# A change to a kernel

A Trainium2 kernel in raw Bass. Each change is traced through the code before it is run; then its result is given, and at the end why.

## The inputs

From the reference program:

~~~python
D_MODEL = 1024
BATCH = 1
SEQ = 256
DEPTH = 2
GRID_W = 64
N_META = 16
HEAD_DIM = 64
N_Q_HEADS = D_MODEL // HEAD_DIM
N_KV_HEADS = 4
GROUP = N_Q_HEADS // N_KV_HEADS
QKV_WIDTH = (N_Q_HEADS + 2 * N_KV_HEADS) * HEAD_DIM
Q_BLOCK = 128
ROPE_AXIS = HEAD_DIM // 2
ROPE_THETA = 10000.0
D_RNN = D_MODEL
N_RG_BLOCKS = 4
RG_BW = D_RNN // N_RG_BLOCKS
CONV_W = 4
CONV_LEFT = 2
RG_C = 8.0
D_FF = 2816
N_ATTN = (DEPTH + 1) // 2
N_REC = DEPTH // 2
NORM_EPS = 1e-6
kernel_name = "hybrid_gqa_rglru_macaron_encoder"
_drawn_inputs = setup_inputs
def setup_inputs(seed: int = 0) -> dict:
    key = jax.random.key(seed)
    ks = jax.random.split(key, 20)
    nrm = lambda k, shape, fan_in: jax.random.normal(k, shape, jnp.float32) * (fan_in ** -0.5)
    a0 = jax.random.uniform(ks[14], (N_REC, 2, D_RNN), jnp.float32, 0.9, 0.999)
    return {
        "x": jax.random.normal(ks[0], (BATCH, SEQ, D_MODEL), jnp.float32),
        "meta_tokens": jax.random.normal(ks[1], (N_META, D_MODEL), jnp.float32),
        "norm_gains": 1.0 + 0.05 * jax.random.normal(ks[2], (DEPTH, 6, D_MODEL), jnp.float32),
        "ffn_w_in": nrm(ks[3], (DEPTH, 2, D_MODEL, 2 * D_FF), D_MODEL),
        "ffn_w_out": nrm(ks[4], (DEPTH, 2, D_FF, D_MODEL), D_FF),
        "attn_w_qkv": nrm(ks[5], (N_ATTN, D_MODEL, QKV_WIDTH), D_MODEL),
        "attn_q_gain": 1.0 + 0.05 * jax.random.normal(ks[6], (N_ATTN, HEAD_DIM), jnp.float32),
        "attn_k_gain": 1.0 + 0.05 * jax.random.normal(ks[7], (N_ATTN, HEAD_DIM), jnp.float32),
        "attn_w_o": nrm(ks[8], (N_ATTN, N_Q_HEADS * HEAD_DIM, D_MODEL), N_Q_HEADS * HEAD_DIM),
        "rec_w_in": nrm(ks[9], (N_REC, D_MODEL, 2 * D_RNN), D_MODEL),
        "rec_conv_w": nrm(ks[10], (N_REC, CONV_W, D_RNN), CONV_W),
        "rec_conv_b": 0.01 * jax.random.normal(ks[11], (N_REC, D_RNN), jnp.float32),
        "rec_gate_w": nrm(ks[12], (N_REC, 2, 2, N_RG_BLOCKS, RG_BW, RG_BW), RG_BW),
        "rec_gate_b": 0.01 * jax.random.normal(ks[13], (N_REC, 2, 2, D_RNN), jnp.float32),
        "rec_lambda": jnp.log(a0) - jnp.log1p(-a0),
        "rec_w_out": nrm(ks[15], (N_REC, D_RNN, D_MODEL), D_RNN),
    }
def setup_inputs(seed=0):
    import zlib
    import numpy as np
    out = dict(_drawn_inputs(seed))
    spreads = {}
    factors = {'rec_conv_b': 4.296, 'rec_gate_b': 34.252}
    for name, (base, spread) in spreads.items():
        noise = np.random.default_rng([zlib.crc32(name.encode()), seed]).standard_normal(out[name].shape)
        drawn = base * np.exp(spread * noise) if base else spread * noise
        out[name] = __import__('jax').numpy.asarray(drawn.astype(out[name].dtype))
    for name, factor in factors.items():
        out[name] = (out[name] * factor).astype(out[name].dtype)
    return out
~~~

## The kernel

This version passes the check below. Parts that the changes do not touch are left out, as marked.

~~~python
from contextlib import ExitStack
import numpy as np
import concourse.bass as bass
from concourse import mybir
ALU = mybir.AluOpType
ACT = mybir.ActivationFunctionType
F32 = mybir.dt.float32
F32R = mybir.dt.float32r
AX_X = mybir.AxisListType.X
P = 128
D = 1024
KC = D // P
SEQ = 256
META = 16
L = SEQ + META
FF = 2816
FC = FF // P
# ... lines 18 to 24 left out
CONVW = 4
CONVL = 2
NB = 4
# ... lines 28 to 31 left out
WEIGHT_SLOTS = 4
UNIT_TILES = 16
# ... lines 34 to 44 left out
U_FFN = [0, U_WO + 4, U_WO + 4 + FFN_UNITS, 0]
U_REC = U_FFN[2] + FFN_UNITS
REC_ORDER = ["x0", "x1", "x2", "x3", "g0", "g1", "e0", "e1", "g2", "g3", "e2", "e3"]
U_ROUT = U_REC + len(REC_ORDER)
U_FFN[3] = U_ROUT + 4
LAST_K = (4, 4, 4, 4, 4, 2)
U_LAST = U_FFN[3] + FFN_IN_UNITS
UNITS = U_LAST + 2 * len(LAST_K)
# ... lines 53 to 58 stand in the diff
VB = 90
C_ID, C_ONES, C_BONES, C_ROT, C_COS, C_SIN = 0, P, P + 1, P + 3, 2 * P + 3, 2 * P + 3 + L
C_N = 2 * P + 3 + 2 * L
NPROJ = 6
# ... lines 63 to 114 left out
def build(nc, x, meta, gains, ffn_in, ffn_out, w_qkv, q_gain, k_gain, w_o, rec_in, conv_w, conv_b,
          gate_w, gate_b, lam, rec_out, consts, out):
    ctx = ExitStack()
    with ctx:
        def sb(name, shape, dt=F32):
            return ctx.enter_context(nc.sbuf_tensor(name, shape, dt))
        def sem(name):
            return ctx.enter_context(nc.semaphore(name))
        h = sb("h", [P, KC, L])
        with nc.sbuf_tensor("rout_x", [P, 2, KC * L], F32) as rout_x:
            pass
        xh, xl = sb("xh", [P, KC, L], F32R), sb("xl", [P, KC, L], F32R)
        raw = sb("raw", [P, WEIGHT_SLOTS, UNIT_TILES * P])
# ... lines 128 to 133 left out
        vec_b = sb("vec_b", [P, VB])
        with nc.sbuf_tensor("split_room", [P, 4, L], F32), nc.sbuf_tensor("split_b", [P, 2, 2, L], F32R) as split_b:
            pass
        tmp = sb("tmp", [P, 8, L])
        pad = sb("pad", [P, 2, L + 4])
        sqb = sb("sqb", [P, 2, L])
        acc = sb("acc", [P, L])
# ... lines 141 to 144 left out
        root = sb("root", [P, L])
# ... lines 146 to 161 left out
        with nc.sbuf_tensor("split_a", [P, 2, 2, L], F32R) as split_a:
            pass
        prow = sb("prow", [P, 4, L])
        with nc.sbuf_tensor("ah", [P, FC, L], F32R) as ah, nc.sbuf_tensor("al", [P, FC, L], F32R) as al:
            pass
        with nc.sbuf_tensor("tok_in", [P, 3, D], F32) as tok_in, nc.sbuf_tensor("vrow", [96, 2, P], F32) as vrow:
            pass
        with nc.sbuf_tensor("qt", [P, QT_N, L], F32) as qt, nc.sbuf_tensor("kd", [P, NKV, L], F32) as kd, \
                nc.sbuf_tensor("vt", [KT, 3, NKV * HD], F32) as vt, nc.sbuf_tensor("pt", [KT, 2, 2, 2, 3, L], F32) as pt:
            pass
        with nc.sbuf_tensor("xc", [P, NB, 2, L], F32) as xc, nc.sbuf_tensor("gr", [P, BLOCKS_HELD, 2, 2, L], F32) as gr, \
                nc.sbuf_tensor("gi", [P, BLOCKS_HELD, 2, 2, L], F32) as gi, nc.sbuf_tensor("gw", [P, BLOCKS_HELD, 2, 2, L], F32) as gw:
# ... lines 174 to 203 left out
                return (a, slice(0, 2 * P)), (a - META, slice(2 * P, L))
            return ((a, slice(0, L)),)
        h_tok, y_tok = (v[:, :, :].rearrange("p c l -> p (c l)")[:, 0:2 * D].rearrange("p (t c) -> p t c", t=2) for v in (mg, tmp))
# ... lines 207 to 212 stand in the diff
        s_rope = sem("rotary_tables_landed")
        s_xin = sem("tokens_landed")
        quarter_landed = [sem(f"first_unit_quarter{i}_landed") for i in range(2)]
        landed = [sem(f"landed{i}") for i in range(WEIGHT_SLOTS)]
        wh_ready, w_ready, out_unit_used = sem("wh_ready"), sem("w_ready"), sem("out_unit_used")
        vecs_t, x_trans = sem("vecs_transposed"), sem("x_transposed")
        lam_a, lam_v = sem("lambda_act"), sem("lambda_dve")
        h_ready, xh_ready, x_ready = sem("h_ready"), sem("xh_ready"), sem("x_ready")
        hsq_ready, hacc_step, pre_sum, pre_root, rc_ready, r_spread, r_ready = (sem(n) for n in (
            "hsq_ready", "hacc_step", "pre_sum", "pre_root", "rc_ready", "r_spread", "r_ready"))
        gu_done, gate_scaled, silu_done, up_scaled, a_full, ah_ready, a_ready = (sem(n) for n in (
            "gu_done", "gate_scaled", "silu_done", "up_scaled", "a_full", "ah_ready", "a_ready"))
        proj_done, sq_ready, mg_ready, acc_step, post_sum, post_root, h_scaled, hacc_set, root_inverted, h_restored = (sem(n) for n in (
            "proj_done", "sq_ready", "mg_ready", "acc_step", "post_sum", "post_root", "h_scaled", "hacc_set", "root_inverted", "h_restored"))
        qk_done, q_squared, q_gained, q_sum, q_step, q_root, q_rot, q_partner, q_cos, q_sin, q_roped, q_spread, q_final = (sem(n) for n in (
            "qk_done", "q_squared", "q_gained", "q_sum", "q_step", "q_root", "q_rot", "q_partner", "q_cos", "q_sin", "q_roped", "q_spread", "q_final"))
        v_done, rsq_ready, v_ready, k_dup = (sem(n) for n in ("v_done", "rsq_ready", "v_ready", "k_dup"))
        s_done, nmax_ready, p_exp, p_inv, p_norm, t_done, pt_ready, pv_done, oh_ready, o_ready = (sem(n) for n in (
            "s_done", "nmax_ready", "p_exp", "p_inv", "p_norm", "t_done", "pt_ready", "pv_done", "oh_ready", "o_ready"))
        xr_done, pad_zero, xr_scaled, conv_step = (sem(n) for n in ("xr_done", "pad_zero", "xr_scaled", "conv_step"))
        rout_landed = [sem(f"rout_landed{i}") for i in range(4)]
        g_done, sig_done, exp_done, tanh_done, rec_step, root_done, ix_done, b_done, scan_done, ysum_done = (sem(n) for n in (
            "g_done", "sig_done", "exp_done", "tanh_done", "rec_step", "root_done", "ix_done", "b_done", "scan_done", "ysum_done"))
        rout_rounded, rout_split, rout_used, y_rounded, y_split = (sem(n) for n in (
            "rout_rounded", "rout_split", "rout_used", "y_rounded", "y_split"))
        e_done, e_scaled, gelu_done, y_full = (sem(n) for n in ("e_done", "e_scaled", "gelu_done", "y_full"))
        s_out, s_gain = sem("out_stored"), sem("last_gain_landed")
        h_turned, h_turned_copied = sem("h_turned"), sem("h_turned_copied")
        last_unit_used, y_done, y_squared, y_sum, y_root, y_gained = (sem(n) for n in (
            "last_unit_used", "y_done", "y_squared", "y_sum", "y_root", "y_gained"))
        y_factor, out_ready = sem("y_factor"), [sem("out_ready0"), sem("out_ready1")]
        vec_ready = sem("vec_ready")
        mg_rounded, mg_split, first_rounded, first_split = (sem(n) for n in ("first_mg_rounded", "first_mg_split", "first_h_rounded", "first_h_split"))
        norm_q_sum, norm_q_root, norm_q_ready, shift_ready, rest_doubled = (sem(n) for n in (
            "norm_q_sum", "norm_q_root", "norm_q_ready", "shift_ready", "rest_doubled"))
        s_vin, wh_half, w_half = (sem(n) for n in ("norm_gains_landed", "wh_half", "w_half"))
# ... lines 249 to 259 left out
        ROUT_W = (raw[:, ROUT_SLOTS[0], :], raw[:, ROUT_SLOTS[1], :], rout_x[:, 0, 0:UNIT_TILES * P], rout_x[:, 1, 0:UNIT_TILES * P])
        ROUT_BANKS = (2, 3, 4, 5)
        def rout_dst(c):
            o = (L - META) * (c // 4)
            return bank[ROUT_BANKS[c % 4]][:, o:o + L - META]
        FFN_OF_PROJ = {0: 0, 2: 1, 3: 2, 5: 3}
        X_OF_FFN = (0, 2, 3, 5)
# ... lines 267 to 270 left out
        PROJ_T0 = [META if n >= 4 else 0 for n in range(NPROJ)]
        FFN_T0 = [0, 0, 0, META]
        ACC = 9
# ... lines 274 to 280 left out
                     "e0": bank[4:6], "e1": bank[0:2], "e2": bank[4:6], "e3": bank[0:2]}
        GATE_BANKS = (bank[6], bank[7], bank[2], bank[3])
# ... lines 283 to 288 stand in the diff
        def y_parts(n):
            hi, lo = (ah[:, 0:2], ah[:, 2:4]) if n == 0 else (split_a[:, 0], split_a[:, 1])
            return hi[:, :, PROJ_T0[4]:L], lo[:, :, PROJ_T0[4]:L]
        block = ctx.enter_context(nc.Block())
        @block.sync
        def _(sp):
            def load(u, it, kn, src):
                if u >= WEIGHT_SLOTS:
                    sp.wait_ge(w_ready, u - WEIGHT_SLOTS + 1 + WEIGHT_SLOTS * it)
                dst = raw[:, slot(u), 0:kn * 256].rearrange("p (k c) -> p k c", k=kn)
                sp.dma_start(dst, src).then_inc(landed[slot(u)], 16)
            def ffn(n):
                u0 = U_FFN[n]
                vin = ffn_in[n // 2, n % 2].rearrange("(k p) c -> p k c", p=P)
                vout = ffn_out[n // 2, n % 2].rearrange("(k p) c -> p k c", p=P)
                def pair(u, it, col):
# ... lines 305 to 313 stand in the diff
                    pair(u0, 0, 0)
                    pair(u0 + 2, 0, 256)
                if n == 0:
                    vectors()
                with sp.Fori(0, 4) as it:
                    pair(u0 + 4, it, 512 * it + 512)
                    pair(u0 + 6, it, 512 * it + 768)
                pair(u0 + 20, 0, 2560)
# ... lines 322 to 324 left out
                with sp.Fori(0, 4) as it:
                    k0 = 0
                    for j, kn in enumerate(OUT_K):
                        load(u0 + FFN_IN_UNITS + j, it, kn, vout[:, k0:k0 + kn, bass.ds(256 * it, 256)])
                        k0 += kn
            def last_out(vout):
                sp.wait_ge(gu_done, 3 * FC + 1)
                sp.dma_start(last_gain, gains[1, 5:6, :].broadcast_to([P, D])).then_inc(s_gain, 16)
                for half in range(2):
                    for j, kn in enumerate(LAST_K):
                        u = U_LAST + len(LAST_K) * half + j
                        sp.wait_ge(w_ready, u - WEIGHT_SLOTS + 1)
                        dst = raw[:, slot(u), 0:kn * 512].rearrange("p (k c) -> p k c", k=kn)
                        sp.dma_start(dst, vout[:, 4 * j:4 * j + kn, 512 * half:512 * half + 512]).then_inc(landed[slot(u)], 16)
            def vectors():
                sp.dma_start(vrow[V_CONVW:V_CONVB, 1, :], conv_w.rearrange("j (c p) -> (j c) p", p=P)).then_inc(s_vec, 16)
                sp.dma_start(vrow[V_CONVB:V_GATEB, 1, :], conv_b.rearrange("(c p) -> c p", p=P)).then_inc(s_vec, 16)
                sp.dma_start(vrow[V_GATEB:V_LAM, 1, :], gate_b.rearrange("d g (c p) -> (d g c) p", p=P)).then_inc(s_vec, 16)
                sp.dma_start(vrow[V_LAM:V_QG, 1, :], lam.rearrange("d (c p) -> (d c) p", p=P)).then_inc(s_vec, 16)
                for row, gain in ((V_QG, q_gain), (V_KG, k_gain)):
                    sp.dma_start(vrow[row:row + 1, 1, :].rearrange("a (n p) -> a n p", n=2),
                                 gain.rearrange("(a b p) -> a b p", a=1, b=1).broadcast_to([1, 2, HD])).then_inc(s_vec, 16)
                sp.dma_start(cst[:, C_ROT:C_N], consts[:, C_ROT:C_N]).then_inc(s_rope, 16)
            sp.dma_start(tok_in[META:TT, 0, :], x[0:TT - META, :]).then_inc(s_xin, 16)
            sp.dma_start(tok_in[0:TT, 1, :], x[TT - META:2 * TT - META, :]).then_inc(s_xin, 16)
            sp.dma_start(tok_in[0:L - 2 * TT, 2, :], x[2 * TT - META:SEQ, :]).then_inc(s_xin, 16)
# ... lines 351 to 360 left out
            for j, what in enumerate(REC_ORDER):
                n, u = int(what[1]), U_REC + j
                sp.wait_ge(w_ready, u - WEIGHT_SLOTS + 1)
                if what[0] == "g":
                    dst = raw[:, slot(u), :].rearrange("p (g k c) -> p g k c", g=4, k=2)
                    for g in range(4):
                        sp.dma_start(dst[:, g], gate_w[g // 2, g % 2, n].rearrange("(k p) c -> p k c", p=P)).then_inc(landed[slot(u)], 16)
                else:
                    c0 = (D if what[0] == "x" else 0) + 256 * n
                    dst = raw[:, slot(u), :].rearrange("p (k c) -> p k c", k=KC)
                    sp.dma_start(dst, v[:, :, c0:c0 + 256]).then_inc(landed[slot(u)], 16)
            v = rec_out.rearrange("(k p) c -> p k c", p=P)
            vin = ffn_in[1, 1].rearrange("(k p) c -> p k c", p=P)
            def out_weights(j):
                sp.dma_start(ROUT_W[j].rearrange("p (k c) -> p k c", k=2), v[:, 2 * j:2 * j + 2, :]).then_inc(rout_landed[j], 16)
            def next_input(j, col):
                u = U_FFN[3] + j
                sp.dma_start(raw[:, slot(u), :].rearrange("p (k c) -> p k c", k=KC), vin[:, :, col:col + 256]).then_inc(landed[slot(u)], 16)
            sp.wait_ge(g_done, 8 * 3)
            out_weights(0)
            sp.wait_ge(g_done, 8 * 4)
            out_weights(1)
            sp.wait_ge(w_ready, U_REC + REC_ORDER.index("e2") + 1)
            next_input(2, 256)
            sp.wait_ge(w_ready, U_REC + REC_ORDER.index("e3") + 1)
            next_input(3, FF + 256)
            sp.wait_ge(rout_split, 1)
            next_input(0, 0)
            sp.wait_ge(e_done, KC)
            out_weights(2)
            out_weights(3)
            sp.wait_ge(rout_split, 2)
            next_input(1, FF)
            ffn(3)
            for t in range(2):
                for half in range(2):
                    cols = slice(D // 2 * half, D // 2 * (half + 1))
                    sp.wait_ge(out_ready[t], half + 1)
                    sp.dma_start(out[t * P:(t + 1) * P, cols], h_tok[:, t, cols]).then_inc(s_out, 16)
            sp.wait_ge(s_out, 16 * 4)
        @block.tensor
        def _(pe):
# ... lines 403 to 424 left out
            def chunk(tiles, k, norm, t0, done=None):
# ... lines 426 to 430 left out
                if done is not None and k == KC - 1:
                    pe.wait_ge(x_ready, ready)
                    for dst, u, tile in tiles:
                        product(dst, u, tile, xh[:, k, t0:L], xl[:, k, t0:L], False, True).then_inc(done, 1)
# ... lines 435 to 439 left out
                pe.wait_ge(x_ready, ready)
                return [pe.matmul(dst, wh[:, slot(u), tile * P:(tile + 1) * P], xl[:, k, t0:L], start=False, stop=k == KC - 1)
                        for dst, u, tile in tiles]
            def first_tiles(tiles):
                ready = {0: (w_half, 1), 2: (w_half, 2), 4: (w_ready, 1)}
                for half in range(2):
# ... lines 446 to 454 left out
                    for k in ks:
                        pe.wait_ge(x_ready, k + 1)
# ... lines 457 to 476 left out
            def ffn(n):
                u0, f0, x0, t0, pj = U_FFN[n], n * FC, X_OF_FFN[n] * KC, FFN_T0[n], X_OF_FFN[n]
# ... lines 479 to 552 left out
                def group(g, it, banks, check):
                    k0 = 0
# ... lines 555 to 806 left out
            def exact(dst, w, x, first, last):
                n = x.shape[-1] // 2
                for half in range(2):
                    cols = slice(half * n, half * n + n)
                    done = pe.matmul(dst[:, cols], w, x[:, cols], start=first and half == 0, stop=last, skip_group_check=True)
# ... lines 812 to 914 left out
        def _(act):
# ... lines 916 to 920 left out
            def x_high(n, c):
# ... lines 922 to 924 left out
                act.activation(xh[:, c, t0:L], h[:, c, t0:L], ACT.Copy, scale=vec_a[:, g:g + 1]).then_inc(xh_ready, 1)
            def h_square(n, c):
                t0 = PROJ_T0[n - 1] if n else 0
                act.activation(tmp[:, c, t0:L], h[:, c, t0:L], ACT.Square).then_inc(hsq_ready, 1)
            def mg_first(pj):
                t0, g = PROJ_T0[pj], GAIN(*PRE_GAIN[pj + 1], 0)
                act.wait_ge(mg_ready, 8 * pj + 1)
                act.activation(mg_hi[:, t0:L], mg[:, 0, t0:L], ACT.Copy, scale=vec_a[:, g:g + 1]).then_inc(mg_rounded, 1)
            def make_x(n):
                t0, g = PROJ_T0[n - 1], GAIN(*PRE_GAIN[n], 0)
                act.wait_ge(h_scaled, 8 * (n - 1) + 1)
                act.activation(first_hi[:, t0:L], h[:, 0, t0:L], ACT.Copy, scale=vec_a[:, g:g + 1]).then_inc(first_rounded, 1)
# ... lines 937 to 941 left out
            def split_half(u, i):
                act.wait_ge(landed[slot(u)], landed_at[u])
                cols = slice(i * KC * P, (i + 1) * KC * P)
                return act.activation(wh[:, slot(u), cols], raw[:, slot(u), cols], ACT.Copy)
            def root_of_h(n):
                act.wait_ge(pre_sum, n + 1)
                act.activation(rc_pre[:, :], SUM_PRE[0:KT, SC:SC + 3], ACT.Sqrt, bias=0.0 if n else EPS).then_inc(pre_root, 1)
            def square_tile(pj, m, b, it=0):
# ... lines 950 to 953 left out
                act.wait_ge(acc_step, ACC * pj + m + 1 + 2 * it)
                act.activation(sqb[:, m % 2, t0:L], bank[b][:, t0:L], ACT.Square).then_inc(sq_ready, 1)
                if isinstance(it, int):
                    act.activation(mg[:, m, t0:L], bank[b][:, t0:L], ACT.Copy, scale=gains_of[:, g:g + 1]).then_inc(mg_ready, 1)
                else:
                    act.activation(mg[:, bass.ds(2 * it + m, 1), t0:L].rearrange("p a l -> p (a l)"), bank[b][:, t0:L],
                                   ACT.Copy, scale=gains_of[:, bass.ds(2 * it + g, 1)]).then_inc(mg_ready, 1)
            def root_of_projection(pj):
                a = PROJ_T0[pj]
                act.wait_ge(post_sum, pj + 1)
                if pj:
                    act.wait_ge(h_restored, 8 * pj)
                act.activation(root[:, a:L], SUM_POST[:, a:L], ACT.Sqrt, bias=EPS).then_inc(post_root, 1)
                act.wait_ge(post_root, pj + 1)
                act.wait_ge(pre_sum, pj + 1)
                act.activation(hacc[:, a:L], root[:, a:L], ACT.Square, scale=EPS_SCALE).then_inc(hacc_set, 1)
# ... lines 970 to 975 left out
            def lambda_exponents():
                act.wait_ge(vec_ready, 3)
                act.activation(small[:, 0, :], vec_b[:, V_LAM:V_QG], ACT.Abs).then_inc(lam_a, 1)
                act.wait_ge(lam_a, 1)
                act.activation(small[:, 1, :], small[:, 0, :], ACT.Exp, scale=-1.0).then_inc(lam_a, 1)
            def ffn(n, after):
                u0, f0, t0, pj = U_FFN[n], n * FC, FFN_T0[n], X_OF_FFN[n]
# ... lines 983 to 1046 left out
                def next_unit(g, j, it, freed):
                    if g < 3:
                        high(u0 + FFN_IN_UNITS + 4 * g + j + 4, it, OUT_K[j], freed)
                    elif after:
                        high(u0 + FFN_UNITS + j, 0, KC, freed)
# ... lines 1052 to 1059 left out
            def copy_h(i):
                t, half = divmod(i, 2)
                act.wait_ge(h_turned, i + 1)
                act.wait_ge(root_inverted, 5)
                act.activation(h_tok[:, t, 512 * half:512 * half + 512], bank[6][:, :], ACT.Copy, scale=root_tok[:, t:t + 1]).then_inc(h_turned_copied, 1)
            def last_out():
# ... lines 1066 to 1068 left out
                def squares(half, t):
# ... lines 1070 to 1072 left out
                    act.activation(junk, last_bank(half, t)[:, :], ACT.Square, accum_out=ysq[:, t, half:half + 1]).then_inc(y_squared, 1)
# ... lines 1074 to 1078 left out
                for t in range(2):
                    squares(1, t)
                    act.wait_ge(y_sum, t + 1)
                    act.wait_ge(y_squared, 3 + t)
# ... lines 1083 to 1092 stand in the diff
            def attention():
                def squared(t):
                    act.wait_ge(qk_done, t + 1)
# ... lines 1096 to 1098 left out
                    for a, cols in row_parts(t) if t >= KT_N else ((t % 2 * L, slice(0, L)),):
                        last = act.activation(qs_row[:, a:a + cols.stop - cols.start], qk_bank(t)[:, cols], ACT.Square)
# ... lines 1101 to 1106 left out
                    act.activation(qp[:, t % 2, :], qk_bank(t)[:, 0:L], ACT.Copy, scale=qg[:, g:g + 1]).then_inc(q_gained, 1)
                def partners(t):
                    act.wait_ge(q_gained, t + 1)
                    act.wait_ge(q_roped, t - 1)
                    for a in range(0, P, HD):
                        for b, c in ((a, a + HD // 2), (a + HD // 2, a)):
                            last = act.activation(pad[b:b + HD // 2, t % 2, 0:L], qp[c:c + HD // 2, t % 2, :], ACT.Copy)
                    last.then_inc(q_partner, 1)
                def root(t):
# ... lines 1116 to 1121 left out
                    act.activation(v, v, ACT.Sqrt, bias=EPS).then_inc(q_root, 1)
# ... lines 1123 to 1155 left out
                def exponents(s):
# ... lines 1157 to 1159 left out
                    for e, a in enumerate(range(first_tile(s), first_tile(s + 1))):
                        act.activation(prow[:, 2 * (s % 2) + e, :], SCORE[s % 2][:, e, 0:L], ACT.Exp,
                                       scale=hq[:, factor_column(a):factor_column(a) + 1], bias=shift[:, a:a + 1],
# ... lines 1163 to 1187 left out
                        exponents(s + 2)
                high(U_WO + 3, 0)
                load_table(ACT.Sqrt)
# ... lines 1191 to 1196 stand in the diff
                    act.activation(conv_parts(n)[0], xc[:, n], ACT.Copy).then_inc(xc_rounded, 1)
                def gates(n, part=range(8)):
                    if n >= BLOCKS_HELD:
                        act.wait_ge(scan_done, 4 * (n - BLOCKS_HELD) + 4)
                    for o in (8 * n + i for i in part):
# ... lines 1202 to 1205 left out
                        act.activation(dst, GATE_BANKS[o % 4][:, 0:L], ACT.Sigmoid, bias=vec_b[:, v:v + 1]).then_inc(sig_done, 1)
                def tangents(n):
# ... lines 1208 to 1210 left out
                    for d in range(2):
                        for i in range(2):
                            act.activation(gw[:, n % BLOCKS_HELD, d, i, :], gr[:, n % BLOCKS_HELD, d, i, :], ACT.Tanh,
                                           scale=c4[:, d, 2 * n + i:2 * n + i + 1]).then_inc(tanh_done, 1)
                def exponents(n):
                    for d in range(2):
                        for i in range(2):
                            v = gr[:, n % BLOCKS_HELD, d, i, :]
                            act.activation(v, v, ACT.Exp, scale=c8[:, d, 2 * n + i:2 * n + i + 1]).then_inc(exp_done, 1)
# ... lines 1220 to 1224 left out
                def gelu(n):
                    act.wait_ge(e_scaled, 2 * n + 2)
                    v = mg[:, 2 * n:2 * n + 2, PROJ_T0[4]:L]
# ... lines 1228 to 1231 left out
                def y_high(n):
                    act.wait_ge(y_full, n + 1)
                    act.activation(y_parts(n)[0], ys[:, 2 * n:2 * n + 2, PROJ_T0[4]:L], ACT.Copy).then_inc(y_rounded, 1)
                unit_high("x3", None, 1)
                root_of_h(4)
# ... lines 1237 to 1244 stand in the diff
                gates(0, range(4, 8))
                tangents(0)
                gates(1)
# ... lines 1248 to 1279 left out
                high(U_FFN[3] + 1, 0, KC, (rout_used, 2))
            def recurrent_out():
                t0 = PROJ_T0[4]
# ... lines 1283 to 1290 stand in the diff
                split_half(U_FFN[3] + 2, 0)
# ... lines 1292 to 1297 stand in the diff
            def take_h(c):
                act.wait_ge(x_trans, c + 1)
                act.wait_ge(h_ready, c)
                act.activation(h[:, c, :], bank[4 + c % 4][:, 0:L], ACT.Copy).then_inc(h_ready, 1)
            def high_part(u, k0, k1, arrived, done):
# ... lines 1303 to 1315 stand in the diff
            for c in range(5, KC):
                take_h(c)
                x_high(0, c)
            high_part(1, 0, 4, (landed[slot(1)], landed_at[1]), wh_half)
            high_part(1, 4, 8, (landed[slot(1)], landed_at[1]), wh_ready)
# ... lines 1321 to 1342 left out
        def _(dve):
            def low(u, it, kn=KC, units=1):
                dve.wait_ge(wh_ready, u + 1 + WEIGHT_SLOTS * it)
                w = raw[:, slot(u), 0:kn * 256]
                dve.tensor_tensor(wl[:, slot(u), 0:kn * 256], w, wh[:, slot(u), 0:kn * 256].bitcast(F32), ALU.subtract).then_inc(w_ready, units)
            def low_x(n, c):
                t0 = PROJ_T0[n - 1] if n else 0
                g = GAIN(*PRE_GAIN[n], c)
                dve.wait_ge(xh_ready, 8 * n + turn_of(n, c) + 1)
                dve.scalar_tensor_tensor(xl[:, c, t0:L], h[:, c, t0:L], vec_a[:, g:g + 1], xh[:, c, t0:L].bitcast(F32),
                                         ALU.mult, ALU.subtract).then_inc(x_ready, 1)
# ... lines 1354 to 1360 left out
            def add_squares(pj, m, it=0):
                t0 = PROJ_T0[pj]
                dve.wait_ge(sq_ready, 8 * pj + m + 1 + 2 * it)
                dve.wait_ge(acc_step, ACC * pj + m + 2 + 2 * it)
                dve.tensor_tensor(acc[:, t0:L], acc[:, t0:L], sqb[:, m % 2, t0:L], ALU.add).then_inc(acc_step, 1)
            def mg_first(pj):
                t0, g = PROJ_T0[pj], GAIN(*PRE_GAIN[pj + 1], 0)
                dve.wait_ge(mg_rounded, pj + 1)
                dve.scalar_tensor_tensor(mg_lo[:, t0:L], mg[:, 0, t0:L], vec_a[:, g:g + 1], mg_hi[:, t0:L].bitcast(F32),
                                         ALU.mult, ALU.subtract).then_inc(mg_split, 1)
            def clear_sum():
                dve.memset(acc[:, :], 0.0).then_inc(acc_step, 2)
            def invert_root(n):
                dve.wait_ge(hacc_set, n)
                dve.reciprocal(root[:, PROJ_T0[n]:L], root[:, PROJ_T0[n]:L]).then_inc(root_inverted, 1)
            def residual(pj):
                n, t0 = pj + 1, PROJ_T0[pj]
                if pj:
                    dve.wait_ge(h_restored, 8 * pj)
                dve.wait_ge(mg_ready, 8 * pj + 8)
                dve.wait_ge(post_root, pj + 1)
                def scale(c):
                    dve.tensor_tensor(h[:, c, t0:L], h[:, c, t0:L], root[:, t0:L], ALU.mult).then_inc(h_scaled, 1)
                def add(c):
                    dve.wait_ge(h_scaled, 8 * pj + c + 1)
                    dve.tensor_tensor(h[:, c, t0:L], h[:, c, t0:L], mg[:, c, t0:L], ALU.add).then_inc(h_ready, 1)
# ... lines 1387 to 1407 left out
            def sum_squares(n):
                t0 = PROJ_T0[n - 1] if n else 0
                dve.wait_ge(hsq_ready, 8 * n + KC)
                dve.tensor_tensor(tmp[:, 4:8, t0:L], tmp[:, 4:8, t0:L], tmp[:, 0:4, t0:L], ALU.add).then_inc(hacc_step, 1)
                dve.wait_ge(hacc_step, 8 * n + 1)
                dve.tensor_tensor(tmp[:, 4:6, t0:L], tmp[:, 4:6, t0:L], tmp[:, 6:8, t0:L], ALU.add).then_inc(hacc_step, 1)
                dve.wait_ge(hacc_step, 8 * n + 2)
                if n == 0:
                    dve.tensor_tensor(hacc[:, :], tmp[:, 4, :], tmp[:, 5, :], ALU.add).then_inc(hacc_step, KC - 2)
                    return
                dve.wait_ge(hacc_set, n)
                dve.tensor_tensor(tmp[:, 4, t0:L], tmp[:, 4, t0:L], tmp[:, 5, t0:L], ALU.add).then_inc(hacc_step, 1)
                dve.wait_ge(hacc_step, 8 * n + 3)
                dve.tensor_tensor(hacc[:, t0:L], hacc[:, t0:L], tmp[:, 4, t0:L], ALU.add).then_inc(hacc_step, KC - 3)
            def ffn(n, after):
                u0, f0, t0, pj = U_FFN[n], n * FC, FFN_T0[n], X_OF_FFN[n]
# ... lines 1424 to 1428 left out
                if n == 3:
                    dve.reciprocal(root_tok[:, :], SUM_PRE[:, SC + 3:SC + 5]).then_inc(root_inverted, 1)
                if n == 0:
                    dve.wait_ge(vecs_t, 2)
                    dve.tensor_copy(vec_b[:, :], bank[6][:, 0:VB]).then_inc(vec_ready, 1)
# ... lines 1434 to 1488 left out
                def group(g, it=0):
# ... lines 1490 to 1494 left out
                    if g < 3:
                        add_squares(pj, 2 * g, it)
                        add_squares(pj, 2 * g + 1, it)
# ... lines 1498 to 1508 left out
            def last_out():
# ... lines 1510 to 1514 left out
                for i in range(6):
                    low(U_LAST + 4 + i, 0)
                for t in range(2):
                    dve.wait_ge(y_squared, t + 1)
                    dve.tensor_scalar(yrt[:, t, 0:1], ysq[:, t, 0:1], 4.0 / D, 4.0 * EPS, ALU.mult, ALU.add).then_inc(y_sum, 1)
                    gained(0, t)
                low(U_LAST + 10, 0)
                low(U_LAST + 11, 0, 2 * LAST_K[-1])
                dve.wait_ge(h_turned_copied, 4)
                for t in range(2):
# ... lines 1525 to 1528 left out
                    for half in range(2):
                        cols = slice(512 * half, 512 * half + 512)
                        dve.wait_ge(y_gained, 2 + t + 1)
# ... lines 1532 to 1546 stand in the diff
                    dve.wait_ge(q_sum, t + 1)
                    if t < KT_N:
                        dve.tensor_tensor(hs[:, t], QSUM[0:KT, 0:6].rearrange("p (c g) -> p c g", g=2),
# ... lines 1550 to 1565 left out
                def times_sin(t):
# ... lines 1567 to 1571 left out
                    else:
                        dve.wait_ge(q_partner, t - TURNED + 1)
                        rows = pad[:, t % 2, 0:L]
                    dve.tensor_tensor(pad[:, t % 2, 0:L], rows, sin, ALU.mult).then_inc(q_sin, 1)
# ... lines 1576 to 1668 left out
                low(U_WO + 3, 0)
            def recurrent():
                def x_scaled(n):
                    for i in range(2):
                        m = 2 * n + i
                        dve.wait_ge(xr_done, m + 1)
                        if n:
                            dve.wait_ge(conv_step, 2 * CONVW * n)
                        dve.tensor_tensor(pad[:, i, CONVL:CONVL + L], REC_BANKS["x%d" % n][i][:, 0:L], r[:, :], ALU.mult).then_inc(xr_scaled, 1)
                def e_part(n):
                    for i in range(2):
                        m, t = 2 * n + i, slice(PROJ_T0[4], L)
                        dve.wait_ge(e_done, m + 1)
                        dve.tensor_tensor(mg[:, m, t], REC_BANKS["e%d" % n][i][:, t], r[:, t], ALU.mult).then_inc(e_scaled, 1)
                def unit_low(what, units):
# ... lines 1684 to 1690 stand in the diff
                            if tap == 0:
# ... lines 1692 to 1700 stand in the diff
                    dve.tensor_tensor(lo, xc[:, n], hi.bitcast(F32), ALU.subtract).then_inc(xc_split, 1)
                def held(tile, n, d):
                    return tile[:, n % BLOCKS_HELD, d].rearrange("p m l -> p (m l)")
# ... lines 1704 to 1708 left out
                def scans(n):
                    for d in range(2):
                        dve.wait_ge(exp_done, 4 * n + 2 * d + 2)
                        dve.wait_ge(rec_step, 2 * n + d + 1)
                        dve.scalar_tensor_tensor(held(gi, n, d), held(gr, n, d), 1.0, held(gi, n, d), ALU.add, ALU.mult).then_inc(b_done, 1)
                        dve.wait_ge(b_done, 2 * n + d + 1)
                        for i in range(2):
# ... lines 1716 to 1718 left out
                            dve.tensor_tensor_scan(o_, a_, b_, 0.0, ALU.mult, ALU.add).then_inc(scan_done, 1)
                def gated_input(n):
                    dve.wait_ge(conv_step, 2 * CONVW * (n + 1))
                    for d in range(2):
                        dve.wait_ge(sig_done, 8 * n + 4 * d + 4)
                        v = gi[:, n % BLOCKS_HELD, d]
                        dve.tensor_tensor(v, v, xc[:, n], ALU.mult).then_inc(ix_done, 1)
                def y_sum(n):
                    dve.wait_ge(scan_done, 4 * n + 4)
                    dve.tensor_tensor(ys[:, 2 * n:2 * n + 2, :], gw[:, n % BLOCKS_HELD, 0], gw[:, n % BLOCKS_HELD, 1], ALU.add).then_inc(ysum_done, 1)
                def y_gated(n):
                    dve.wait_ge(gelu_done, n + 1)
                    dve.wait_ge(ysum_done, n + 1)
                    s, t = slice(2 * n, 2 * n + 2), slice(PROJ_T0[4], L)
                    dve.tensor_tensor(ys[:, s, t], ys[:, s, t], mg[:, s, t], ALU.mult).then_inc(y_full, 1)
                def rout_low(j):
                    dve.wait_ge(rout_rounded, j + 1)
                    dve.tensor_tensor(wl[:, ROUT_SLOTS[j], :], ROUT_W[j], wh[:, ROUT_SLOTS[j], :].bitcast(F32), ALU.subtract).then_inc(rout_split, 1)
                def y_low(n):
# ... lines 1738 to 1754 stand in the diff
                conv(2)
                unit_low("e1", 1)
                x_scaled(3)
# ... lines 1758 to 1760 left out
                gated_input(1)
                e_part(0)
                scans(0)
# ... lines 1764 to 1783 stand in the diff
                y_sum(2)
                y_gated(2)
                scans(3)
                y_sum(3)
                y_gated(3)
                low(U_FFN[3], 0, KC, 5)
                low(U_FFN[3] + 1, 0)
# ... lines 1791 to 1797 stand in the diff
                def link(ins):
                    steps[0] += 1
# ... lines 1800 to 1803 left out
                link(dve.tensor_scalar(w, e, 2.0, None, ALU.add))
# ... lines 1805 to 1808 left out
                for k in (13, 11, 9, 7, 5, 3):
                    link(dve.scalar_tensor_tensor(p, p, 1.0 / k, zz, ALU.add, ALU.mult))
                link(dve.scalar_tensor_tensor(p, p, 1.0, z, ALU.add, ALU.mult))
                link(dve.tensor_scalar(m0, vec_b[:, V_LAM:V_QG], -1.0, 0.0, ALU.mult, ALU.max))
                link(dve.scalar_tensor_tensor(m0, p, 2.0, m0, ALU.mult, ALU.add))
                link(dve.tensor_scalar(c4[:, :, :].rearrange("p d c -> p (d c)"), m0, 4.0, None, ALU.mult))
                link(dve.tensor_scalar(c8[:, :, :].rearrange("p d c -> p (d c)"), m0, -8.0, None, ALU.mult))
                link(dve.tensor_scalar(qg[:, 0:1], vec_b[:, V_QG:V_QG + 1], HD ** -0.5, None, ALU.mult))
                link(dve.tensor_copy(qg[:, 1:2], vec_b[:, V_KG:V_KG + 1]))
            dve.memset(warm[:, :], 1.0).then_inc(warm_set, 1)
            dve.memset(acc[:, :], 0.0).then_inc(acc_step, 2)
            dve.memset(pad[:, :, :], 0.0).then_inc(pad_zero, 1)
            def low_part(u, k0, k1, rounded, done):
                dve.wait_ge(*rounded)
                cols = slice(2 * P * k0, 2 * P * k1)
                dve.tensor_tensor(wl[:, slot(u), cols], raw[:, slot(u), cols], wh[:, slot(u), cols].bitcast(F32), ALU.subtract).then_inc(done, 1)
# ... lines 1825 to 1841 stand in the diff
            for c in range(4, KC):
                low_x(0, c)
            low_part(1, 0, 4, (wh_half, 3), w_half)
            low_part(1, 4, 8, (wh_ready, 2), w_ready)
            dve.tensor_scalar(vec_h[:, :], vec_a[:, :], 0.5, None, ALU.mult).then_inc(vec_ready, 1)
            low(2, 0)
            sum_squares(0)
            low(3, 0)
# ... lines 1850 to 1855 left out
            dve.memset(pad[:, :, 0:CONVL], 0.0).then_inc(pad_zero, 1)
            dve.memset(pad[:, :, CONVL + L:], 0.0).then_inc(pad_zero, 1)
# ... lines 1858 to 1861 left out
        def _(pool):
            def restore(n):
                t0 = PROJ_T0[n]
# ... lines 1865 to 1872 stand in the diff
                def times_cos(t):
                    pool.wait_ge(q_gained, t + 1)
# ... lines 1875 to 1877 left out
                def roped(t):
                    pool.wait_ge(q_sin, t + 1)
                    pool.wait_ge(q_cos, t + 1)
                    if t < KT_N:
                        last = pool.tensor_tensor(qn[:, t, :], qc[:, t % 2, :], pad[:, t % 2, 0:L], ALU.add)
                    for a, cols in row_parts(t) if t >= KT_N else ():
                        a += 2 * L * ((t - KT_N) // 2)
                        n = cols.stop - cols.start
                        last = pool.tensor_tensor(qt_row[:, a:a + n], qc[:, t % 2, cols], pad[:, t % 2, cols], ALU.add)
# ... lines 1887 to 1895 left out
                    roped(t)
            rotary()
# ... lines 1898 to 1904 stand in the diff
_OUT = (1, SEQ, D)
def kernel(**inputs):
# ... lines 1907 to 1921 left out
~~~

## The check

Each version is built for the chip and then run in the instruction-level simulator with its race detector on. The run must end, and the outputs must be finite and agree with the reference within bounds. A version can fail by a data race, a semaphore race, a deadlock, NaN or inf, wrong values, a read of memory that it has not written, or a refusal by the build. The simulator fills memory that was never written with NaN and refuses most reads of bytes that still belong to an earlier tile.

## Change 1, to the kernel above

~~~diff
--- before.py
+++ after.py
@@ -53,6 +53,7 @@
 BLOCKS_HELD = 3
 GATES_SPLIT = 2
 ROUT_SPLIT = 2
+TAPPED = 2
 ROUT_PLAN = [(c, 0, 2) for c in range(KC)] + [(c, 2, 4) for c in range(KC)] + [(c, 4, 6) for c in range(6)] + [(c, 6, 8) for c in range(6)] + [(6, 4, 8), (7, 4, 8)]
 GAIN = lambda layer, i, c: (layer * 6 + i) * KC + c
 V_CONVW, V_CONVB, V_GATEB, V_LAM, V_QG, V_KG = 0, 32, 40, 72, 88, 89
@@ -207,6 +208,7 @@
         last_gain = prow[:, :, :].rearrange("p c l -> p (c l)")[:, 0:D]
         junk = pad[:, :, :].rearrange("p c l -> p (c l)")[:, 0:D // 2]
         gates_used = sem("gates_used")
+        first_tapped = sem("first_tapped")
         xc_rounded, xc_split = sem("conv_rounded"), sem("conv_split")
         s_in, s_vec = sem("gains_landed"), sem("vectors_landed")
         table_loaded, warm_set = sem("table_loaded"), sem("warm_set")
@@ -283,6 +285,8 @@
         mg_hi, mg_lo, first_hi, first_lo = split_a[:, 0, 0], split_a[:, 0, 1], split_a[:, 1, 0], split_a[:, 1, 1]
         def turn_of(n, c):
             return (c - 1) % KC if n else c
+        def rout_square(m):
+            return (sqb[:, m % 2] if m % 4 > 1 else pad[:, m % 2, 0:L])[:, PROJ_T0[4]:L]
         def conv_parts(n):
             v = split_a if n == 0 else split_b
             return v[:, 0], v[:, 1]
@@ -305,9 +309,7 @@
                     load(u, it, KC, vin[:, :, bass.ds(col, 256)])
                     load(u + 1, it, KC, vin[:, :, bass.ds(col + FF, 256)])
                 if n == 0:
-                    for k0, k1, done in ((0, 2, quarter_landed[0]), (2, 4, quarter_landed[1]), (4, 8, landed[0])):
-                        sp.dma_start(raw[:, 0, 256 * k0:256 * k1].rearrange("p (k c) -> p k c", k=k1 - k0),
-                                     vin[:, k0:k1, 0:256]).then_inc(done, 16)
+                    sp.dma_start(raw[:, 0, 256 * 4:256 * 8].rearrange("p (k c) -> p k c", k=4), vin[:, 4:8, 0:256]).then_inc(landed[0], 16)
                     load(1, 0, KC, vin[:, :, FF:FF + 256])
                     pair(2, 0, 256)
                 elif n < 3:
@@ -1083,10 +1085,10 @@
                     act.activation(yrt[:, t, 1:2], ysq[:, t, 1:2], ACT.Sqrt, scale=4.0 / D, bias=yrt[:, t, 0:1]).then_inc(y_root, 1)
             def projection(pj, u0):
                 for g in range(4):
-                    if g == 3:
-                        mg_first(pj)
                     square_tile(pj, 2 * g, PROJ_BANKS[pj][g][0])
                     square_tile(pj, 2 * g + 1, PROJ_BANKS[pj][g][1])
+                    if g == 1:
+                        mg_first(pj)
                     if g < 3:
                         high(u0 + g + 4, 0)
                 root_of_projection(pj)
@@ -1191,6 +1193,12 @@
             def recurrent():
                 def unit_high(what, freed, units):
                     high(U_REC + REC_ORDER.index(what), 0, KC, freed, units)
+                def first_tap(n):
+                    act.wait_ge(xr_scaled, 2 * n + 2)
+                    for i in range(2):
+                        m = 2 * n + i
+                        act.activation(xc[:, n, i, :], pad[:, i, 0:L], ACT.Identity, scale=vec_b[:, V_CONVW + m:V_CONVW + m + 1],
+                                       bias=vec_b[:, V_CONVB + m:V_CONVB + m + 1]).then_inc(first_tapped, 1)
                 def conv_high(n):
                     act.wait_ge(conv_step, 2 * CONVW * (n + 1))
                     act.wait_ge(hacc_step, 8 * 4 + 8)
@@ -1237,8 +1245,10 @@
                 unit_high("g0", (xr_done, 4), 1)
                 load_table(ACT.Sigmoid)
                 unit_high("g1", (xr_done, 4), 1)
+                first_tap(0)
                 unit_high("e0", (xr_done, 6), 1)
                 conv_high(0)
+                first_tap(1)
                 unit_high("e1", (xr_done, 8), 1)
                 gates(0, range(4))
                 conv_high(1)
@@ -1283,8 +1293,8 @@
                 for m in range(KC):
                     g = GAIN(*POST_GAIN[4], m)
                     act.wait_ge(proj_done, 8 * 4 + m + 1)
-                    act.wait_ge(acc_step, ACC * 4 + m + 1)
-                    act.activation(sqb[:, m % 2, t0:L], rout_dst(m), ACT.Square).then_inc(sq_ready, 1)
+                    act.wait_ge(acc_step, ACC * 4 + max(2, m - 1))
+                    act.activation(rout_square(m), rout_dst(m), ACT.Square).then_inc(sq_ready, 1)
                     act.activation(mg[:, m, t0:L], rout_dst(m), ACT.Copy, scale=vec_a[:, g:g + 1]).then_inc(mg_ready, 1)
                     if m == 0:
                         mg_first(4)
@@ -1292,6 +1302,10 @@
                 root_of_projection(4)
             act.dma_start(tok_in[0:META, 0, :], meta).then_inc(s_xin, 16)
             act.dma_start(cst[:, 0:C_ROT], consts[:, 0:C_ROT]).then_inc(s_in, 16)
+            first_in = ffn_in[0, 0].rearrange("(k p) c -> p k c", p=P)
+            for q in range(2):
+                act.dma_start(raw[:, 0, 512 * q:512 * q + 512].rearrange("p (k c) -> p k c", k=2),
+                              first_in[:, 2 * q:2 * q + 2, 0:256]).then_inc(quarter_landed[q], 16)
             act.dma_start(vrow[:, 0, :], gains.rearrange("l i (c p) -> (l i c) p", p=P)).then_inc(s_vin, 16)
             act.wait_ge(warm_set, 1)
             load_table(ACT.Sqrt)
@@ -1303,13 +1317,13 @@
                 act.wait_ge(*arrived)
                 cols = slice(2 * P * k0, 2 * P * k1)
                 act.activation(wh[:, slot(u), cols], raw[:, slot(u), cols], ACT.Copy).then_inc(done, 1)
+            high_part(0, 0, 2, (quarter_landed[0], 16), wh_half)
+            high_part(0, 2, 4, (quarter_landed[1], 16), wh_half)
             take_h(1)
             act.wait_ge(vec_ready, 1)
             x_high(0, 0)
-            high_part(0, 0, 2, (quarter_landed[0], 16), wh_half)
             x_high(0, 1)
             x_high(0, 2)
-            high_part(0, 2, 4, (quarter_landed[1], 16), wh_half)
             x_high(0, 3)
             x_high(0, 4)
             high_part(0, 4, 8, (landed[0], landed_at[0]), wh_ready)
@@ -1532,15 +1546,17 @@
                         dve.scalar_tensor_tensor(h_tok[:, t, cols], y_tok[:, t, cols], yrt[:, t, 1:2], h_tok[:, t, cols],
                                                  ALU.mult, ALU.add).then_inc(out_ready[t], 1)
             def projection(pj, u0):
-                for g in range(4):
-                    if g == 3:
-                        mg_first(pj)
+                for g in range(3):
                     add_squares(pj, 2 * g)
-                    if g < 3:
-                        add_squares(pj, 2 * g + 1)
+                    add_squares(pj, 2 * g + 1)
+                    if g < 2:
                         low(u0 + g + 4, 0)
                     if g == 0:
                         invert_root(pj)
+                    if g == 1:
+                        mg_first(pj)
+                add_squares(pj, 6)
+                low(u0 + 6, 0)
                 residual(pj)
             def attention():
                 def head_root_in(t):
@@ -1684,7 +1700,7 @@
                     low(U_REC + REC_ORDER.index(what), 0, KC, units)
                 def conv(n):
                     dve.wait_ge(xr_scaled, 2 * n + 2)
-                    for tap in range(CONVW):
+                    for tap in range(1 if n < TAPPED else 0, CONVW):
                         for i in range(2):
                             m = 2 * n + i
                             v = V_CONVW + tap * KC + m
@@ -1692,9 +1708,12 @@
                                 dve.tensor_scalar(xc[:, n, i, :], pad[:, i, 0:L], vec_b[:, v:v + 1],
                                                   vec_b[:, V_CONVB + m:V_CONVB + m + 1], ALU.mult, ALU.add).then_inc(conv_step, 1)
                             else:
-                                dve.wait_ge(conv_step, 2 * (CONVW * n + tap) + i - 1)
+                                if tap == 1 and n < TAPPED:
+                                    dve.wait_ge(first_tapped, 2 * n + i + 1)
+                                else:
+                                    dve.wait_ge(conv_step, 2 * (CONVW * n + tap) + i - 1)
                                 dve.scalar_tensor_tensor(xc[:, n, i, :], pad[:, i, tap:tap + L], vec_b[:, v:v + 1], xc[:, n, i, :],
-                                                         ALU.mult, ALU.add).then_inc(conv_step, 1)
+                                                         ALU.mult, ALU.add).then_inc(conv_step, 2 if tap == 1 and n < TAPPED else 1)
                 def conv_low(n):
                     hi, lo = conv_parts(n)
                     dve.wait_ge(xc_rounded, n + 1)
@@ -1738,17 +1757,23 @@
                     hi, lo = y_parts(n)
                     dve.wait_ge(y_rounded, n + 1)
                     dve.tensor_tensor(lo, ys[:, 2 * n:2 * n + 2, PROJ_T0[4]:L], hi.bitcast(F32), ALU.subtract).then_inc(y_split, 1)
+                def restored(chunks):
+                    dve.wait_ge(root_inverted, 4)
+                    dve.wait_ge(x_ready, 8 * 4 + 8)
+                    dve.wait_ge(hsq_ready, 8 * 4 + 8)
+                    for c in chunks:
+                        dve.tensor_tensor(h[:, c, PROJ_T0[4]:L], h[:, c, PROJ_T0[4]:L], root[:, PROJ_T0[4]:L], ALU.mult).then_inc(h_restored, 1)
                 unit_low("x3", 1)
                 rc_of_h(4)
                 invert_root(4)
                 r_of_h(4)
                 x_scaled(0)
+                unit_low("g0", 1)
                 conv(0)
-                unit_low("g0", 1)
                 conv_low(0)
                 x_scaled(1)
+                unit_low("g1", 1)
                 conv(1)
-                unit_low("g1", 1)
                 conv_low(1)
                 unit_low("e0", 1)
                 x_scaled(2)
@@ -1764,20 +1789,24 @@
                 y_sum(0)
                 rooted(1)
                 e_part(1)
+                restored(range(0, 3))
                 unit_low("e2", 3)
                 scans(1)
                 y_sum(1)
                 unit_low("e3", 1)
                 gated_input(2)
                 gated_input(3)
+                restored(range(3, 5))
                 y_gated(0)
                 y_gated(1)
                 e_part(2)
+                restored(range(5, 6))
                 rout_low(0)
                 y_low(0)
                 rout_low(1)
                 y_low(1)
                 e_part(3)
+                restored(range(6, 8))
                 rooted(2)
                 rooted(3)
                 scans(2)
@@ -1791,7 +1820,9 @@
             def recurrent_out():
                 mg_first(4)
                 for m in range(7):
-                    add_squares(4, m)
+                    dve.wait_ge(sq_ready, 8 * 4 + m + 1)
+                    dve.wait_ge(acc_step, ACC * 4 + m + 2)
+                    dve.tensor_tensor(acc[:, PROJ_T0[4]:L], acc[:, PROJ_T0[4]:L], rout_square(m), ALU.add).then_inc(acc_step, 1)
                 residual(4)
             def softplus():
                 steps = [0]
@@ -1825,17 +1856,18 @@
             def copy_h(c):
                 dve.wait_ge(x_trans, c + 1)
                 dve.tensor_copy(h[:, c, :], bank[4 + c % 4][:, 0:L]).then_inc(h_ready, 1)
+            low_part(0, 0, 2, (wh_half, 1), w_half)
             copy_h(0)
             dve.wait_ge(vecs_t, 1)
             dve.tensor_copy(vec_a[:, :], bank[3][:, 0:96]).then_inc(vec_ready, 1)
             dve.wait_ge(h_ready, 2)
-            for c in range(2, 5):
-                copy_h(c)
-            low_part(0, 0, 2, (wh_half, 1), w_half)
+            copy_h(2)
+            copy_h(3)
+            low_part(0, 2, 4, (wh_half, 2), w_half)
+            copy_h(4)
             dve.wait_ge(vec_ready, 1)
             low_x(0, 0)
             low_x(0, 1)
-            low_part(0, 2, 4, (wh_half, 2), w_half)
             low_x(0, 2)
             low_x(0, 3)
             low_part(0, 4, 8, (wh_ready, 1), w_ready)
@@ -1865,8 +1897,6 @@
                 pool.wait_ge(root_inverted, n)
                 pool.wait_ge(x_ready, 8 * n + 8)
                 pool.wait_ge(hsq_ready, 8 * n + 8)
-                if n == 4:
-                    pool.wait_ge(y_full, NB)
                 for c in range(KC):
                     pool.tensor_tensor(h[:, c, t0:L], h[:, c, t0:L], root[:, t0:L], ALU.mult).then_inc(h_restored, 1)
             def rotary():
@@ -1898,7 +1928,6 @@
             restore(1)
             restore(2)
             restore(3)
-            restore(4)
 _INS = ["x", "meta_tokens", "norm_gains", "ffn_w_in", "ffn_w_out", "attn_w_qkv", "attn_q_gain", "attn_k_gain",
         "attn_w_o", "rec_w_in", "rec_conv_w", "rec_conv_b", "rec_gate_w", "rec_gate_b", "rec_lambda", "rec_w_out"]
 _LAYERED = _INS[5:]
~~~

### Trace

1. Hunks in order.
- `TAPPED = 2`; new semaphore `first_tapped`; new `rout_square(m)`, which picks `sqb` or `pad`.
- SP keeps only the `vin[:, 4:8, 0:256]` load of unit 0. The two quarter loads go to the ACT queue.
- `projection` on ACT and DVE: `mg_first` moves to after group 1, and `low(u0 + 6)` follows `add_squares(pj, 6)`.
- ACT gets `first_tap`, writing `xc` from `pad` for n = 0, 1. DVE `conv` skips tap 0 there, and tap 1 increments `conv_step` by 2.
- `recurrent_out`: squares go through `rout_square`, with looser `acc_step` waits.
- ACT and DVE start-up: `high_part`, `low_part` and `copy_h` are reordered.
- DVE `recurrent`: `unit_low("g0")` and `unit_low("g1")` move ahead of the convs. `restored` on DVE replaces Pool's `restore(4)`, and the `y_full` wait goes.

2. Start-up loads. For q = 0, 1 the ACT DMA writes `raw[:, 0, 512q:512q+512]` from k = 2q, 2q+1. These are the bytes SP wrote before. Each increments its own `quarter_landed[q]` by 16, and the readers wait for 16. `landed[0]` still receives only the k = 4..7 load. The Trainium skill's DMA page gives plain loads to SP or ACT alike and says completion is known only at the full 16; both hold here. The names `first_in` and `q` are defined at their use.

3. Start-up order, as a possible deadlock. ACT runs both quarter `high_part`s (`wh_half` 1, 2), then `take_h(1)`, which waits for `x_trans` 2 and `h_ready` 1. DVE runs `low_part(0, 0, 2, (wh_half, 1), w_half)`, needing only a DMA and ACT, then `copy_h(0)` (h_ready 1). `take_h(1)` makes it 2, which DVE awaits before `copy_h(2)`, `copy_h(3)` (4). `low_part(0, 2, 4, ...)` waits for `wh_half` 2, reached before `take_h(1)`. `copy_h(4)` gives 5, and `take_h(5)` waits for 5. `w_half` still goes 1, 2 for halves in that order, matching `{0: (w_half, 1), 2: (w_half, 2)}`. `high_part(1, 0, 4, ...)` later makes `wh_half` 3. No printed wait points backwards.

4. `projection`, taken with pj = 1. Counts on `acc_step` start at 9 + 2; add m brings 9 + 3 + m. ACT's square m waits for 9 + m + 1: m = 2 needs 12 (add 0), m = 6 needs 16 (add 4), m = 7 needs 17 (add 5). DVE adds 0,1 | 2,3 | 4,5 | 6. Add 6 needs `sq_ready` 8 + 7, from ACT square 6, which follows `high(u0 + 6)` on ACT and needs no `low(u0 + 6)`. That `low` then finds its `wh_ready`. Could `mg_first` cross? ACT order is squares 2,3, `mg_first`, `high(u0 + 5)`; DVE is adds 2,3, `low(u0 + 5)`, `mg_first`. DVE's waits are all for things ACT reaches without DVE's later steps, so the order is free of a cycle.

5. Does the earlier `mg_hi` write strike live `prow`? `split_a` is released just before `prow` is allocated, and both take 4·L columns, so they can overlap. ACT's `mg_first` follows square 0, which scales a finished projection bank. A finished output projection needs the attention outputs, so the probability rows have been consumed. The moved write still stands behind that dependency.

6. Convolution, n = 0. `first_tap(0)` waits for `xr_scaled` 2, then writes `xc[:, 0, i]`, giving `first_tapped` 1, 2. DVE tap 1: i = 0 waits for 1, count to 2; i = 1 waits for 2, count to 4. Tap 2 i = 0 waits for 3, so 4 is needed and both tap 1 results exist; i = 1 waits for 4. Tap 3 waits for 5 and 6. The total is 8, equal to `2 * CONVW`. For n = 1: `first_tapped` 3, 4; counts 10, 12; tap 2 waits for 11, 12; the end is 16. n = 2 keeps tap 0 and single increments to 24.

7. Can `x_scaled(1)` overwrite `pad` while ACT still reads it? It waits for `conv_step` 8, which needs tap 1 of both i, which waited for `first_tapped` 2. The same chain covers `x_scaled(2)` with 16. The margins `pad[:, :, 0:CONVL]` are zeroed on DVE before the scaled writes that ACT waits for; any explicit `pad_zero` wait is in lines left out. `vec_b` was awaited by ACT in `lambda_exponents` (`vec_ready` 3). Identity with [P,1] scale and bias is a legal ACTIVATE form.

8. Deadlock around the taps. ACT: g0, g1 (`xr_done` 4), `first_tap(0)`, e0 (`xr_done` 6), `conv_high(0)`, `first_tap(1)`, e1. DVE: `x_scaled(0)`, g0, `conv(0)`, `conv_low(0)`, `x_scaled(1)`, g1, `conv(1)`. `conv_high(0)` needs `conv_step` 8, which needs `first_tap(0)`, earlier on ACT. `conv_low(0)` needs `conv_high(0)`. `first_tap(1)` needs `x_scaled(1)`, before `conv(1)`. The `w_ready` order g0, g1, e0 is unchanged. A cycle would need an awaited ACT step that is itself held, directly or through another engine, for a DVE step at or behind the waiting one; none is printed.

9. `recurrent_out`. m = 0,1 use `pad`; 2,3 `sqb`; 4,5 `pad`; 6,7 `sqb`. Buffer reuse: m = 4 waits for 36 + 3, add 0's count; m = 5 for 4 (add 1); m = 6 for 5 (add 2); m = 7 for 6 (add 3). m = 0..3 wait for 38, the cleared sum. DVE add m waits for `sq_ready` 33 + m and reads the same `rout_square(m)`. The last square still lands in `sqb[:, 1]`, as before. `pad`'s last convolution readers precede the gates and hence `proj_done`. ACT's waits on PE are unchanged, so bank use is unaltered.

10. `restored`. Removed Pool waits: `root_inverted` 4, `x_ready` 40, `hsq_ready` 40, `y_full` 4. The first three are repeated. `y_full` marks `ys`, which the multiply does not touch. Chunks 0–2, 3–4, 5, 6–7 are eight increments: 24 to 32. `root_of_projection(4)` and `residual(4)` wait for 32.

11. Two engines now increment `h_restored`: is a wait ambiguous? DVE's `residual(3)` waits for 24 first, after all of Pool's increments. ACT's wait for 24 precedes the `hacc_set` 4 that `invert_root(4)` requires, and the first `restored` follows that. The values cannot be met by mixed increments. Next, `root`: ACT rewrites it only after 32, so no read is overtaken.

12. Weighing. The riskiest new access is ACT's read of `pad` and write of `xc` in `first_tap`; `dve.wait_ge(first_tapped, 2 * n + i + 1)` followed by the `conv_step` total of 8 closes it. The second is the shared `h_restored`, ordered by `residual(3)`. No fault stands in the printed lines; the residue is omitted waits around pad zeroing and PE. A pass is forecast.

Verdict before the run: it passes the check (chance of passing: 85 in 100).

### Result

The version passed the check. It also gave the right result on a Trainium2 chip.

## Why change 1 passed

A near version failed with a semaphore race:

~~~text
SemaphoreRace: DVE (I-10817) waits for semaphore $179 conv_step >= 2, which can be met by Activation (I-8692) (incremented it to 2) and also by DVE (I-10815) (incremented it to 3): on hardware the wait may pass after either.
~~~

From that version to this one:

~~~diff
--- before.py
+++ after.py
@@ -209,4 +209,5 @@
         junk = pad[:, :, :].rearrange("p c l -> p (c l)")[:, 0:D // 2]
         gates_used = sem("gates_used")
+        first_tapped = sem("first_tapped")
         xc_rounded, xc_split = sem("conv_rounded"), sem("conv_split")
         s_in, s_vec = sem("gains_landed"), sem("vectors_landed")
@@ -1198,5 +1199,5 @@
                         m = 2 * n + i
                         act.activation(xc[:, n, i, :], pad[:, i, 0:L], ACT.Identity, scale=vec_b[:, V_CONVW + m:V_CONVW + m + 1],
-                                       bias=vec_b[:, V_CONVB + m:V_CONVB + m + 1]).then_inc(conv_step, 1)
+                                       bias=vec_b[:, V_CONVB + m:V_CONVB + m + 1]).then_inc(first_tapped, 1)
                 def conv_high(n):
                     act.wait_ge(conv_step, 2 * CONVW * (n + 1))
@@ -1708,7 +1709,10 @@
                                                   vec_b[:, V_CONVB + m:V_CONVB + m + 1], ALU.mult, ALU.add).then_inc(conv_step, 1)
                             else:
-                                dve.wait_ge(conv_step, 2 * (CONVW * n + tap) + i - 1)
+                                if tap == 1 and n < TAPPED:
+                                    dve.wait_ge(first_tapped, 2 * n + i + 1)
+                                else:
+                                    dve.wait_ge(conv_step, 2 * (CONVW * n + tap) + i - 1)
                                 dve.scalar_tensor_tensor(xc[:, n, i, :], pad[:, i, tap:tap + L], vec_b[:, v:v + 1], xc[:, n, i, :],
-                                                         ALU.mult, ALU.add).then_inc(conv_step, 1)
+                                                         ALU.mult, ALU.add).then_inc(conv_step, 2 if tap == 1 and n < TAPPED else 1)
                 def conv_low(n):
                     hi, lo = conv_parts(n)
~~~

The easiest place to break is the handoff of `xc` from ACT to DVE, since DVE's tap 1 reads in place what `first_tap` writes.

In the near version `first_tap` incremented `conv_step`, as DVE's taps did. For n = 0, tap 1, the waits `2 * (CONVW * n + tap) + i - 1` are 1 for i = 0 and 2 for i = 1. Once ACT's first increment made 1, DVE's i = 0 could finish and make 2 itself, before ACT had written `xc[:, 0, 1, :]`. The message states this: `conv_step >= 2` can be met by Activation I-8692 or by DVE I-10815. By value, I-10817 is tap 1, i = 1; the other two are likely `first_tap` i = 1 and tap 1, i = 0. A chip run of that version: not run.

Here ACT alone increments `first_tapped` and `dve.wait_ge(first_tapped, 2 * n + i + 1)` waits for the exact half. `conv_step` is incremented by DVE alone, and the 2 at tap 1 keeps its total at 8 per n, so the waits of `conv_high`, `x_scaled` and later taps keep their values. The rule, from the message: a wait must not be satisfiable by either of two unordered increments. Before the change all taps ran on DVE, so `conv_step` had a single incrementing engine.

The trace in hindsight. The forecast was right. Step 6 decided it: `first_tapped` 1, 2 then 3, 4, and `conv_step` 2, 4, 5, 6, 7, 8 then 10 to 16, with every wait met by one definite increment. Step 7 adds that `x_scaled(1)` at 8 cannot overtake ACT's read of `pad`.

Step 7 left the `pad_zero` wait to left-out lines, and step 5 assumed the output projection's dependency on the attention outputs, whose TensorE lines are not printed. The simulator run met no race at either, nor on the `h_restored` count that step 11 orders at 24; the chip run gave the right result.

To carry over. When one step of a single-engine chain moves to another engine, check whether both engines now increment the chain's semaphore and whether any wait value can be reached without the moved step. If the step gets its own semaphore, recount the old one's total for its other waiters.
